# A change to a kernel

A Trainium2 kernel in raw Bass. Each change is traced through the code before it is run; then its result is given, and at the end why.

## The inputs

From the reference program:

~~~python
D_MODEL = 1024
BATCH = 1
SEQ = 1024
DEPTH = 1
DEC_BATCH = 8
DEC_SEQ = 4
PAST_LEN = 8192
PAGE_SIZE = 128
D_RG = D_MODEL
RG_BLOCKS = 8
RG_BLOCK_W = D_RG // RG_BLOCKS
RG_C = 8.0
CONV_W = 4
D_SSD = D_MODEL
SSD_HEAD_DIM = 64
SSD_HEADS = D_SSD // SSD_HEAD_DIM
SSD_GROUPS = 2
SSD_STATE = 128
SSD_CHUNK = 128
D_SSD_CONV = D_SSD + 2 * SSD_GROUPS * SSD_STATE
D_XA = D_MODEL
MEM_HEADS = 4
MEM_HEAD_DIM = D_XA // MEM_HEADS
N_MEM = 256
D_MIX = D_RG + D_SSD + D_XA
IN_SIZES = (D_RG, D_RG, D_SSD_CONV, D_SSD, SSD_HEADS, D_XA, D_XA)
D_IN = sum(IN_SIZES)
DEEPNORM_ALPHA = (2 * DEPTH) ** 0.25
DEEPNORM_BETA = (8 * DEPTH) ** -0.25
LN_EPS = 1e-5
RMS_EPS = 1e-5
kernel_name = 'hymba_style_rglru_ssd_memxattn_step'
~~~

The reference program's inputs, by name, type and shape:

~~~text
x_prompt: float32 [1, 1024, 1024]
x_sample: float32 [8, 4, 1024]
mem_prompt: float32 [1, 256, 1024]
state_rg_conv: float32 [1, 8, 3, 1024]
state_rg_h: float32 [1, 8, 1024]
state_ssd_conv: float32 [1, 8, 3, 1536]
state_ssd_h: float32 [1, 8, 16, 64, 128]
cache_mem_k: float32 [1, 8, 256, 4, 256]
cache_mem_v: float32 [1, 8, 256, 4, 256]
w_in: float32 [1, 1024, 6672]
rg_conv_w: float32 [1, 4, 1024]
rg_conv_b: float32 [1, 1024]
w_rg_a: float32 [1, 8, 128, 128]
b_rg_a: float32 [1, 1024]
w_rg_i: float32 [1, 8, 128, 128]
b_rg_i: float32 [1, 1024]
rg_lambda: float32 [1, 1024]
ssd_conv_w: float32 [1, 4, 1536]
ssd_conv_b: float32 [1, 1536]
ssd_dt_bias: float32 [1, 16]
ssd_a_log: float32 [1, 16]
ssd_d: float32 [1, 16]
ssd_norm_g: float32 [1, 1024]
w_mem_k: float32 [1, 1024, 1024]
w_mem_v: float32 [1, 1024, 1024]
w_out: float32 [1, 3072, 1024]
ln_g: float32 [1, 1024]
ln_b: float32 [1, 1024]
~~~

## The kernel

This version passes the check below. Parts that the changes do not touch are left out, as marked.

~~~python
from contextlib import ExitStack
import concourse.bass as bass
from concourse import mybir
import numpy as np
F32 = mybir.dt.float32
F32R = mybir.dt.float32r
ALU = mybir.AluOpType
ACT = mybir.ActivationFunctionType
AX = mybir.AxisListType
P = 128
D = 1024
NT = D // P
SEQ, NB, DS = 1024, 8, 4
ST = NB * DS
T = SEQ + ST
CW = T // 3
LP = SEQ - 2 * CW
K1 = 3
PADW = K1 + SEQ + NB * (K1 + DS)
CV = PADW - K1
XBC = 12
NG, HG, HD, NS = 2, 8, 64, 128
NH = NG * HG
Q = 128
NC = SEQ // Q
MH, MD, NM = 4, 256, 256
NTT = (T + P - 1) // P
ALPHA = 2.0 ** 0.25
EPS = 1e-5
UNIT = 1024
RAW, SLOTS = 3, 5
D_BCAST, D_TURN = 10, 13
HSLOTS = 5
SB = CW // 2
AHEAD = SLOTS - 1
PARTS = 4
U_RG = 0
U_ORG = U_RG + 2 * NT
U_XBC = U_ORG + 8
U_Z = U_XBC + XBC
U_OSSD = U_Z + NT
U_WK = U_OSSD + 8
U_WV = U_WK + NT
U_Q = U_WV + 8
U_XG = U_Q + NT
U_OXA = U_XG + NT
UNITS = U_OXA + 8
J_RG = 0
J_DT = J_RG + 2 * NT
J_XBC = J_DT + 1
J_Z = J_XBC + XBC
J_Q = J_Z + NT
J_XG = J_Q + NT
IN_SHAPES = dict(
# ... lines 55 to 60 left out
OUT_SHAPES = dict(
# ... lines 62 to 64 left out
class Steps:
    def __init__(self, eng, sem):
        self.eng, self.sem, self.n = eng, sem, 0
    def did(self, ins):
        ins.then_inc(self.sem, 1)
        self.n += 1
    def settle(self):
        self.eng.wait_ge(self.sem, self.n)
def sample(ap):
    return ap[:, SEQ:T].rearrange("p (b i) -> p b i", i=DS)
def padded_samples(ap):
    return ap[:, K1 + SEQ:PADW].rearrange("p (b j) -> p b j", j=K1 + DS)
def hybrid_step(nc, A, O):
    with ExitStack() as top:
        sem_names = {}
        def sem(name):
            s = top.enter_context(nc.semaphore(name))
            sem_names[name] = s
            return s
        def sb(stack, name, shape, dt=F32):
            return stack.enter_context(nc.sbuf_tensor(name, shape, dt))
# ... lines 86 to 91 left out
        ident = sb(top, "ident", [P, P])
        identr = sb(top, "identr", [P, P], F32R)
        bank = top.enter_context(nc.psum_tensor("bank", [P, 8, 512], F32))
        scratch = nc.dram_tensor("partial", [T, D], F32, kind="Internal").ap()
# ... lines 96 to 105 left out
        c_par = sb(cg, "c_par", [P, XBC, 5])
        c_state = sb(cg, "c_state", [P, XBC, NB * K1])
        d_hp = sb(cg, "d_hp", [NH, 4])
        with ExitStack() as c:
            d_w = sb(c, "d_w", [P, NT * NH])
            d_wh = sb(c, "d_wh", [P, NT * NH], F32R)
            d_wl = sb(c, "d_wl", [P, NT * NH], F32R)
            r_par = sb(c, "r_par", [P, NT, 8])
            r_der = sb(c, "r_der", [P, 3, NT])
            r_tmp = sb(c, "r_tmp", [P, 5, NT])
            r_state = sb(c, "r_state", [P, NT, NB * K1])
            r_h0 = sb(c, "r_h0", [P, NT, NB])
            r_edge = sb(c, "r_edge", [P, NT, 27])
            r_last = sb(c, "r_last", [P, NT, 9])
            r_w = sb(c, "r_w", [P, 2, 2 * P])
            r_xpad = sb(c, "r_xpad", [P, PADW + 1])
            r_u = sb(c, "r_u", [P, PADW + 1])
            r_th = sb(c, "r_th", [P, PADW + 1])
            r_v = sb(c, "r_v", [P, PADW + 1])
            r_a = sb(c, "r_a", [P, PADW + 1])
            r_t = sb(c, "r_t", [P, PADW + 1])
            r_g = sb(c, "r_g", [P, T])
        with ExitStack() as co:
            o_mh = sb(co, "o_mh", [P, 2, NT, P], F32R)
            o_ml = sb(co, "o_ml", [P, 2, NT, P], F32R)
            with ExitStack() as ca:
                o_half = sb(ca, "o_half", [P, PARTS, D // 2])
                with ExitStack() as c:
                    d_z = sb(c, "d_z", [NH, SB])
                    d_e = sb(c, "d_e", [NH, SB])
                    d_w1 = sb(c, "d_w1", [NH, SB])
                    d_lw = sb(c, "d_lw", [NH, SB])
                    d_m = sb(c, "d_m", [NH, SB])
                    d_ts = sb(c, "d_ts", [48, T])
                    d_da = sb(c, "d_da", [NH, T])
                    d_acum = sb(c, "d_acum", [NH, T])
                    d_keep = sb(c, "d_keep", [NH, Q + ST])
                    d_al = sb(c, "d_al", [NH, 16])
                    d_el = sb(c, "d_el", [NH, 16])
                    d_dg = sb(c, "d_dg", [NH, 16, NH])
                    d_ones = sb(c, "d_ones", [NH, P])
                    d_c1 = sb(c, "d_c1", [P, P])
                    d_c2 = sb(c, "d_c2", [ST, ST])
                    d_c3 = sb(c, "d_c3", [48, NH])
                z_ss = sb(ca, "z_ss", [P, NG, T])
                z_r = sb(ca, "z_r", [P, NG, NTT])
                z_one = sb(ca, "z_one", [P, 2])
                with ExitStack() as c:
                    z_t = sb(c, "z_t", [P, T])
                    z_sq = sb(c, "z_sq", [P, T])
# ... lines 156 to 208 left out
        proj_ready = sem("proj_ready")
        proj_evac = sem("proj_evac")
# ... lines 211 to 214 left out
        act_step, dve_step = sem("act_step"), sem("dve_step")
# ... lines 216 to 224 left out
        mix_hi, mix_lo = sem("mix_hi"), sem("mix_lo")
        out_ready, out_added = sem("out_ready"), sem("out_added")
        part_in = [sem(f"part_in{i}") for i in range(PARTS)]
        part_out = [sem(f"part_out{i}") for i in range(PARTS)]
        ln_in, ln_var, ln_std = sem("ln_in"), sem("ln_var"), sem("ln_std")
        d_in, d_hi, d_lo, d_last, d_decay = sem("d_in"), sem("d_hi"), sem("d_lo"), sem("d_last"), sem("d_decay")
        d_acum_ready, d_exp, d_diag, d_bcast, d_turned = (sem("d_acum_ready"), sem("d_exp"), sem("d_diag"), sem("d_bcast"),
                                                    sem("d_turned"))
        d_rows, dw_in, d_free = sem("d_rows"), sem("dw_in"), sem("d_free")
        d_block, d_evac = sem("d_block"), sem("d_evac")
        out_unit = sem("out_unit")
        lo_dve = sem("lo_dve")
        c_in, c_conv, c_tanh, c_out = sem("c_in"), sem("c_conv"), sem("c_tanh"), sem("c_out")
        k_turned, k_bcast, k_seg = sem("k_turned"), sem("k_bcast"), sem("k_seg")
        k_ea, k_exp, k_m, k_y, k_yd = sem("k_ea"), sem("k_exp"), sem("k_m"), sem("k_y"), sem("k_yd")
        k_zero, k_st, k_hd, k_stored = sem("k_zero"), sem("k_st"), sem("k_hd"), sem("k_stored")
        hs_in = [sem(f"hs_in{i}") for i in range(HSLOTS)]
        hs_out = [sem(f"hs_out{i}") for i in range(HSLOTS)]
        z_const, z_sqd, z_ssd, z_sum, z_std, z_rinv, z_g = (sem("z_const"), sem("z_sqd"), sem("z_ssd"), sem("z_sum"),
# ... lines 244 to 271 left out
        def split_ready(n):
            if n in lo_by_dve:
                return lo_dve, n - lo_by_dve[0] + 1
            return lo_done, n + 1 - (len(lo_by_dve) if n >= U_Q else 0)
        def enter_after(eng, name):
            eng.wait_ge(phase_done, 3 * phases[name])
        def end_phase(eng, name):
            eng.drain().then_inc(phase_done, 1)
            enter_after(eng, name)
        def part_source(n):
            s, half, tt = n // (2 * NTT), n % (2 * NTT) // NTT, n % NTT
            rows = slice(tt * P, min(T, tt * P + P))
            cols = slice(0, D) if s == 2 and half else slice(512 * half, 512 * half + 512)
            return (A["x_tok"] if s == 0 else scratch)[rows, cols]
# ... lines 286 to 288 left out
            def load_units(a, b):
                for n in range(a, b):
                    if n >= RAW:
                        sp.wait_ge(*split_ready(n - RAW))
                    sp.dma_start(wraw[:, n % RAW, :], A["w_stream"][n]).then_inc(unit_landed[n % RAW], 16)
# ... lines 294 to 319 left out
            def store_state(o):
                sp.wait_ge(k_hd, 2 * NC + o + 1)
                sp.dma_start(O["h_sample"][o % NB][:, 512 * (o // NB):512 * (o // NB) + 512],
                             e_h[:, o % HSLOTS, :]).then_inc(hs_out[o % HSLOTS], 16)
# ... lines 324 to 344 left out
            def load_cache(n):
                if n >= 2:
                    sp.wait_ge(b_used, n - 1)
                src = A["cache_k"][n] if n < NB else A["cache_v"][n - NB]
                sp.dma_start(b_kv[:, n % 2, :], src.rearrange("p a c -> p (a c)")).then_inc(b_in[n % 2], 16)
# ... lines 350 to 361 left out
            def lo_units(a, b):
                for n in range(a, b):
                    pool.wait_ge(hi_done, n + 1)
                    nc.gpsimd.tensor_tensor(wlo[:, n % SLOTS, :], wraw[:, n % RAW, :],
                                            whi[:, n % SLOTS, :].bitcast(F32), ALU.subtract).then_inc(lo_done, 1)
# ... lines 367 to 386 left out
        def _(pe):
            mm = nc.tensor.matmul
            def split_product(out, lh, ll, rh, rl, first, last):
                mm(out, lh, rh, start=first, stop=False)
                mm(out, lh, rl, start=False, stop=False)
                return mm(out, ll, rh, start=False, stop=last)
            def project(j, wh, wl, m, bank_free):
                for c in range(3):
                    bank_free(c)
                    for k in range(NT):
                        if j == J_RG and c == 0:
                            pe.wait_ge(x_lo, k + 1)
                        cols = slice(CW * c, CW * c + CW)
                        last = split_product(bank[0:m, 3 * (j % 2) + c, 0:CW], wh[:, k * m:(k + 1) * m],
                                             wl[:, k * m:(k + 1) * m], xh[:, k, cols], xl[:, k, cols],
                                             k == 0, k == NT - 1)
                    last.then_inc(proj_ready, 1)
            def project_unit(j, n, bank_free):
                pe.wait_ge(*split_ready(n))
                project(j, whi[:, n % SLOTS, :], wlo[:, n % SLOTS, :], P, bank_free)
            def project_all(j, n, tiles, freed, before):
                for k in range(tiles):
                    def bank_free(c):
                        if k >= 2:
                            pe.wait_ge(freed, before + 3 * (k - 2) + c + 1)
                    project_unit(j + k, n + k, bank_free)
            def out_project(s, base, after_step=lambda n: None):
# ... lines 414 to 428 left out
                for n in range(2 * NTT * s, 2 * NTT * (s + 1)):
                    tt = n % NTT
                    def begin(n):
                        pe.wait_ge(mix_lo, n + 1)
                        if n >= len(banks):
                            pe.wait_ge(out_added, n - len(banks) + 1)
# ... lines 435 to 439 left out
                    elif tt == NTT - 2:
                        begin(n)
                        begin(n + 1)
                        for j in range(4):
# ... lines 444 to 446 left out
                            last = products(n + 1, j, True)
                            last.then_inc(out_ready if j == 3 else out_unit, 1)
                    after_step(n)
            for i in range(NT):
                def x_bank_free(c):
                    if i:
                        pe.wait_ge(proj_evac, 3 * (i - 1) + c + 1)
                def g_bank_free(c):
                    if i:
                        pe.wait_ge(gate_used, 3 * (i - 1) + c + 1)
# ... lines 457 to 465 left out
                        mm(bank[:, 6 + w, 0:CV // 3], r_w[:, i % 2, w * P:(w + 1) * P], r_u[:, cols],
                           start=True, stop=True).then_inc(rg_gates, 1)
            pe.wait_ge(d_lo, 1)
            pe.wait_ge(proj_evac, 3 * NT)
            project(J_DT, d_wh, d_wl, NH, lambda c: None)
            end_phase(pe, "R")
            def ssd_prelude(n):
                if n == D_BCAST:
                    pe.wait_ge(d_diag, 1)
                    mm(bank[:, 7, 0:16 * NH], d_ones[:], d_dg[:].rearrange("p a b -> p (a b)"),
                       start=True, stop=True).then_inc(d_bcast, 1)
                if n == D_TURN:
                    pe.wait_ge(d_decay, 1)
                    pe.wait_ge(d_free, 1)
                    for k in range(NTT):
                        m = min(P, T - k * P)
                        last = nc.tensor.transpose(bank[0:m, 7, k * 48:(k + 1) * 48], d_ts[:, k * P:k * P + m],
                                                   ident[0:48, 0:48])
                    last.then_inc(d_turned, 1)
# ... lines 485 to 488 left out
            def before_scan(e, t0, q, g, mask):
# ... lines 490 to 494 left out
                nc.tensor.transpose(bank[0:q, 1, 0:P], bc[:, g, tk], ident[:])
                mm(bank[0:q, 1, P:P + q], bc[:, g, tk], bc[:, 2 + g, tk], start=True, stop=True).then_inc(k_turned, 1)
                if e:
                    pe.wait_ge(k_exp, e)
# ... lines 499 to 518 left out
            def within_chunk(q, xs, decayed):
                for h in range(HG):
                    r = HD * (h % 2)
                    last = mm(bank[r:r + HD, 5, (h // 2) * q:(h // 2 + 1) * q], xs[:, h, :], decayed[:, h, :],
                              start=True, stop=True)
                last.then_inc(k_y, 1)
# ... lines 525 to 566 left out
            def square_sums(n):
                if n == 2 * NTT:
                    pe.wait_ge(z_const, 1)
                    for g in range(NG):
                        pe.wait_ge(z_ssd, 3 * g + 3)
                        for tt in range(NTT):
                            m = min(P, T - tt * P)
                            last = mm(bank[0:m, 6, g * NTT + tt:g * NTT + tt + 1], z_ss[:, g, tt * P:tt * P + m],
                                      z_one[:, 0:1], start=True, stop=True)
                    last.then_inc(z_sum, 1)
# ... lines 577 to 602 left out
            def turn(t):
                pe.wait_ge(a_n, t + 1)
                if t:
                    pe.wait_ge(a_te, t)
                for i in range(NT):
                    last = nc.tensor.transpose(bank[:, 2 + i // 4, (i % 4) * P:(i % 4 + 1) * P],
                                               a_p[:, i // 2, (i % 2) * P:(i % 2 + 1) * P], ident[:])
                last.then_inc(a_t, 1)
            def attend(t):
                pe.wait_ge(a_te, t + 1)
                if t:
                    pe.wait_ge(a_od, t)
                for i in range(NT):
                    for m in range(2):
                        last = mm(bank[:, 4 + i // 4, (i % 4) * P:(i % 4 + 1) * P], vm[:, m, i * P:(i + 1) * P],
                                  a_pt[:, 2 * (i // 2) + m, :], start=(m == 0), stop=(m == 1))
                last.then_inc(a_o, 1)
            def sample_scores(b):
                pe.wait_ge(b_in[b % 2], 16 * (b // 2 + 1))
                for h in range(MH):
                    for d in range(2):
                        i = 2 * h + d
                        last = mm(bank[0:ST, 6 + h // 2, (h % 2) * NM:(h % 2 + 1) * NM], b_q[:, i, b * ST:(b + 1) * ST],
                                  b_kv[:, b % 2, i * NM:(i + 1) * NM], start=(b == 0 and d == 0 and h % 2 == 0),
                                  stop=(b == NB - 1 and d == 1), skip_group_check=True)
                last.then_inc(b_used, 1)
# ... lines 629 to 643 left out
            def sample_values(b):
                n = NB + b
                pe.wait_ge(b_in[n % 2], 16 * (n // 2 + 1))
                for i in range(NT):
                    for m in range(2):
                        last = mm(bank[:, 6, i * ST + b * DS:i * ST + (b + 1) * DS],
                                  b_kv[:, n % 2, m * D + i * P:m * D + (i + 1) * P],
                                  b_pt[:, 2 * (i // 2) + m, b * DS:(b + 1) * DS], start=(m == 0), stop=(m == 1))
                last.then_inc(b_used, 1)
            for k in range(NT):
                def bank_free(c):
                    if k >= 2:
                        pe.wait_ge(gate_used, 6 * NT + 3 * (k - 2) + c + 1)
# ... lines 657 to 671 left out
        def _(act):
# ... lines 673 to 675 left out
            def hi_units(upto):
                for n in range(his[0], min(upto, UNITS)):
                    act.wait_ge(unit_landed[n % RAW], 16 * (n // RAW + 1))
                    if n >= SLOTS:
                        act.wait_ge(*unit_used(n - SLOTS))
                    fn(whi[:, n % SLOTS, :], wraw[:, n % RAW, :], ACT.Copy).then_inc(hi_done, 1)
                his[0] = max(his[0], min(upto, UNITS))
            def evac(j, c, dst):
                act.wait_ge(proj_ready, 3 * j + c + 1)
                fn(dst[:, CW * c:CW * c + CW], bank[:, 3 * (j % 2) + c, 0:CW], ACT.Copy).then_inc(proj_evac, 1)
            def evac_padded(j, c, dst):
                act.wait_ge(proj_ready, 3 * j + c + 1)
                src = bank[:, 3 * (j % 2) + c, 0:CW]
                if c < 2:
                    fn(dst[:, K1 + CW * c:K1 + CW * c + CW], src, ACT.Copy).then_inc(proj_evac, 1)
                else:
                    fn(dst[:, K1 + CW * c:K1 + SEQ], src[:, 0:LP], ACT.Copy)
                    fn(padded_samples(dst)[:, :, K1:], src[:, LP:CW].rearrange("p (b i) -> p b i", i=DS),
                       ACT.Copy).then_inc(proj_evac, 1)
            def gate_thirds(j, dst):
                for c in range(3):
                    act.wait_ge(proj_ready, 3 * j + c + 1)
                    fn(dst[:, CW * c:CW * c + CW], bank[:, 3 * (j % 2) + c, 0:CW], ACT.Tanh, scale=0.5).then_inc(gate_tanh, 1)
            def softplus(turn, e, w, lw):
                act.wait_ge(sp_dve, 2 * turn + 1)
                fn(e, e, ACT.Exp).then_inc(sp_act, 1)
                act.wait_ge(sp_dve, 2 * turn + 2)
                fn(lw, w, ACT.Ln).then_inc(sp_act, 1)
            def out_steps(s, base, after_step=lambda n: None):
                part = o_full if s == 2 else o_half
                def load(n):
                    if n >= PARTS:
                        act.wait_ge(part_out[n % PARTS], 16 * (n // PARTS))
                    back = (2 * NTT,) if s < 2 or n % (2 * NTT) < NTT else (2 * NTT, NTT)
                    for b in back if s else ():
                        act.wait_ge(part_out[(n - b) % PARTS], 16 * ((n - b) // PARTS + 1))
                    src = part_source(n)
                    act.dma_start(part[0:src.shape[0], n % PARTS, 0:src.shape[1]], src).then_inc(part_in[n % PARTS], 16)
                def store(n):
                    act.wait_ge(out_added, n + 1)
                    if part_source(n).shape[1] == D:
                        act.wait_ge(ln_done, 2 * (n - 5 * NTT) + 2)
                    src = part_source(n)
                    tt = n % NTT
                    dst = O["y"][tt * P:tt * P + src.shape[0]] if src.shape[1] == D else (
                        scratch[tt * P:tt * P + src.shape[0], 512 * (n // NTT % 2):512 * (n // NTT % 2) + 512])
                    act.dma_start(dst, part[0:src.shape[0], n % PARTS, 0:src.shape[1]]).then_inc(part_out[n % PARTS], 16)
                n0 = 2 * NTT * s
                load(n0)
                if s == 2:
                    act.dma_start(o_ln[:].rearrange("p a b -> p (a b)"),
                                  A["ln"].rearrange("a b -> (a b)").partition_broadcast(P)).then_inc(ln_in, 16)
                for n in range(n0, n0 + 2 * NTT + 1):
                    q = n - n0
                    if q < 2 * NTT:
                        m = min(P, T - n % NTT * P)
                        if n >= 2:
                            act.wait_ge(out_ready, n - 1)
                        fn(o_mh[:, n % 2, :, 0:m], mix[:, :, n % NTT * P:n % NTT * P + m], ACT.Copy).then_inc(mix_hi, 1)
                    hi_units(base + (5 if q < NTT - 1 else 8 if q <= NTT else 9 if q < 2 * NTT - 1 else 12))
                    if s == 2 and q > NTT:
                        m = min(P, T - (n - 1) % NTT * P)
                        act.wait_ge(ln_var, q - NTT)
                        fn(o_mv[0:m, 2:3], o_mv[0:m, 1:2], ACT.Sqrt, bias=o_mv[0:m, 3:4]).then_inc(ln_std, 1)
                    if q >= 2:
                        store(n - 2)
                    if q < 2 * NTT - 1:
                        load(n + 1)
                    after_step(q - 1)
                store(n0 + 2 * NTT - 1)
                hi_units(base + 12)
                for i in range(PARTS):
                    act.wait_ge(part_out[i], 16 * len([n for n in range(n0 + 2 * NTT) if n % PARTS == i]))
            for k in range(NT):
                act.wait_ge(x_in[k], 16)
                fn(xh[:, k, :], mix[:, k, :], ACT.Copy).then_inc(x_hi, 1)
                if k == 0:
                    hi_units(1)
            hi_units(4)
            act.wait_ge(dw_in, 96)
            fn(d_wh[:], d_w[:], ACT.Copy).then_inc(d_hi, 1)
            softplus(0, r_tmp[:, 1, :], r_tmp[:, 2, :], r_tmp[:, 3, :])
            act.wait_ge(ident_in, 16)
            fn(identr[:], ident[:], ACT.Copy).then_inc(ident_r, 1)
            act.wait_ge(rpar_ready, 1)
            for i in range(NT):
                if i:
                    act.wait_ge(gate_mixed, i)
                for c in range(3):
                    evac_padded(J_RG + 2 * i, c, r_xpad)
                hi_units(2 * i + 5)
                gate_thirds(J_RG + 2 * i + 1, r_g)
                hi_units(2 * i + 6)
                for c in range(3):
                    cols = slice(K1 + c * (CV // 3), K1 + (c + 1) * (CV // 3))
                    for w, dst in ((0, r_th), (1, r_v)):
                        act.wait_ge(rg_gates, 6 * i + 2 * c + w + 1)
                        fn(dst[:, cols], bank[:, 6 + w, 0:CV // 3], ACT.Tanh, scale=0.5,
                           bias=r_der[:, 1 + w, i:i + 1]).then_inc(rg_tanh, 1)
                act.wait_ge(rg_tanh, 6 * i + 6)
                cols = slice(K1, K1 + CV)
                cp = r_der[:, 0, i:i + 1]
                own.did(fn(r_a[:, cols], r_th[:, cols], ACT.Exp, scale=cp, bias=cp))
                fn(r_t[:, cols], r_th[:, cols], ACT.Tanh, scale=cp, bias=cp).then_inc(rg_decay, 1)
                own.settle()
                act.wait_ge(rg_conv, i + 1)
                fn(r_xpad[:, cols], r_a[:, cols], ACT.Square).then_inc(rg_decay, 1)
                act.wait_ge(rg_s, i + 1)
                fn(r_xpad[:, cols], r_t[:, cols], ACT.Sqrt, scale=-0.25).then_inc(rg_root, 1)
            act.wait_ge(gate_mixed, NT)
            act.dma_start(O["rg_edge"], r_edge[:]).then_inc(stored, 16)
            act.dma_start(O["rg_last"], r_last[:]).then_inc(stored, 16)
            act.wait_ge(stored, 32)
            end_phase(act, "R")
            def ssd_prelude(q):
                if q == 0:
                    act.wait_ge(d_in, 64)
                    own.did(fn(s_maskr[:], d_c1[:], ACT.Copy))
                    own.did(fn(s_smaskr[:], d_c2[:], ACT.Copy))
                    own.did(fn(s_sel[:], d_c3[:].unsqueeze(2).to_broadcast([48, NH, HD]), ACT.Copy))
                    own.did(fn(s_nsel[:], d_c3[:], ACT.Copy, scale=-1.0))
                    own.did(fn(d_hp[:, 2:3], d_hp[:, 1:2], ACT.Exp))
                if 0 <= q < 6:
                    act.wait_ge(proj_ready, 3 * J_DT + q // 2 + 1)
                    if q:
                        act.wait_ge(d_block, q)
                    src = bank[0:NH, 3 * (J_DT % 2) + q // 2, SB * (q % 2):SB * (q % 2) + SB]
                    last = fn(d_z[:], src, ACT.Identity, bias=d_hp[:, 0:1])
                    last.then_inc(proj_evac, 1) if q % 2 else last.then_inc(d_evac, 1)
                    softplus(1 + q, d_e[:], d_w1[:], d_lw[:])
                if q == 7:
                    act.wait_ge(d_acum_ready, NC + 1)
                    fn(s_acs[0:NH, :], d_acum[:], ACT.Copy).then_inc(d_hi, 1)
                    act.wait_ge(d_last, 1)
                    fn(d_el[:], d_al[:], ACT.Exp).then_inc(d_exp, 1)
                if q == 8:
                    act.wait_ge(d_rows, 1)
                    fn(d_ts[32:48, :], d_da[:], ACT.Exp).then_inc(d_decay, 1)
            out_steps(0, U_ORG, ssd_prelude)
            end_phase(act, "O0")
# ... lines 816 to 828 left out
            def exponentials(e, q, decays, scores, factors):
                act.wait_ge(k_seg, e + 1)
                if 2 <= e < 2 * NC or e > 2 * NC:
                    act.wait_ge(k_y, e - 1 if q == Q else e)
                fn(decays, scores, ACT.Exp).then_inc(k_exp, 1)
                act.wait_ge(k_bcast, e + 1)
                if e:
                    act.wait_ge(k_yd, e)
                fn(factors, bank[:, 7, 0:4 * q].rearrange("p (t i) -> p t i", t=4), ACT.Exp).then_inc(k_ea, 1)
# ... lines 838 to 855 left out
            def deviations(q):
                if q == 0:
                    act.wait_ge(z_sum, 1)
                    act.wait_ge(z_const, 2)
                    sums = bank[:, 6, 0:NG * NTT].rearrange("p (g t) -> p g t", g=NG)
                    fn(z_r[:, :, 0:NC], sums[:, :, 0:NC], ACT.Sqrt, scale=1.0 / (4 * P), bias=z_one[:, 1:2]).then_inc(z_std, 1)
                    fn(z_r[0:ST, :, NC:NTT], sums[0:ST, :, NC:NTT], ACT.Sqrt, scale=1.0 / (4 * P),
                       bias=z_one[0:ST, 1:2]).then_inc(z_std, 1)
# ... lines 864 to 878 left out
            for k in range(NT):
                for c in range(3):
                    evac(J_Q + k, c, mix[:, k, :])
                hi_units(U_Q + k + 5)
            def exps(src, mx, sm, dst, ready):
                for h in range(MH):
                    last = fn(dst[:, h, :], src(h), ACT.Exp, scale=MD ** -0.5, bias=mx[:, h:h + 1],
                              accum_out=sm[:, h:h + 1])
                    if h < MH - 1:
                        own.did(last)
                last.then_inc(ready, 1)
# ... lines 890 to 907 left out
                    fn(b_pt[:].rearrange("p a b -> p (a b)"), bank[:, 7, 0:NT * ST], ACT.Copy).then_inc(b_te, 1)
            end_phase(act, "X")
            out_steps(2, U_OXA)
            end_phase(act, "O2")
        @block.vector
        def _(dve):
            own = Steps(dve, dve_step)
            tt_, ts_, stt = nc.vector.tensor_tensor, nc.vector.tensor_scalar, nc.vector.scalar_tensor_tensor
            copy = nc.vector.tensor_copy
            def softplus(turn, z, e, w, lw, m, out):
                stt(e, z, -1.0, z, ALU.mult, ALU.min).then_inc(sp_dve, 1)
                dve.wait_ge(sp_act, 2 * turn + 1)
                ts_(w, e, 1.0, None, ALU.add).then_inc(sp_dve, 1)
                dve.wait_ge(sp_act, 2 * turn + 2)
                for step in (lambda: ts_(w, w, -1.0, None, ALU.add),
                             lambda: ts_(m, w, 0.0, None, ALU.is_equal),
                             lambda: tt_(w, w, m, ALU.add),
                             lambda: nc.vector.reciprocal(w, w),
                             lambda: tt_(w, e, w, ALU.mult),
                             lambda: tt_(lw, lw, w, ALU.mult),
                             lambda: tt_(m, m, e, ALU.mult),
                             lambda: tt_(lw, lw, m, ALU.add),
                             lambda: stt(out, z, 0.0, lw, ALU.max, ALU.add)):
                    own.did(step())
                    own.settle()
            def convolve(src, dst, w, b, ready):
                own.did(ts_(dst[:, K1:PADW], src[:, 0:CV], w(0), b, ALU.mult, ALU.add))
                for k in range(1, 4):
                    own.settle()
                    last = stt(dst[:, K1:PADW], src[:, k:k + CV], w(k), dst[:, K1:PADW], ALU.mult, ALU.add)
                    if k < 3:
                        own.did(last)
                last.then_inc(ready, 1)
            def edges(dst, src):
                copy(dst[:, 0:3], src[:, SEQ:SEQ + K1])
                copy(dst[:, 3:27].rearrange("p (b j) -> p b j", j=K1), padded_samples(src)[:, :, DS:DS + K1])
            def fill_history(dst, state):
                own.did(copy(padded_samples(dst)[:, :, 0:K1], state.rearrange("p (b j) -> p b j", j=K1)))
            def gate_thirds(j, n, buf, kept=None):
                for c in range(3):
                    dve.wait_ge(gate_tanh, 3 * n + c + 1)
                    cols = slice(CW * c, CW * c + CW)
                    if c == 2 and kept is not None:
                        own.did(stt(kept, buf[:, SEQ:T], 1.0, bank[:, 3 * (j % 2) + c, LP:CW], ALU.add, ALU.mult))
                        cols = slice(CW * c, SEQ)
                    stt(buf[:, cols], buf[:, cols], 1.0, bank[:, 3 * (j % 2) + c, 0:cols.stop - cols.start], ALU.add,
                        ALU.mult).then_inc(gate_used, 1)
                dve.wait_ge(gate_used, 3 * n + 3)
            def out_steps(s, after_step=lambda q: None, before_first=lambda: None):
                n0 = 2 * NTT * s
                part = o_full if s == 2 else o_half
                banks = out_banks[s]
                if s == 2:
                    own.did(nc.vector.memset(o_mv[:, 3:4], EPS))
                for n in range(n0, n0 + 2 * NTT + 1):
                    if n < n0 + 2 * NTT:
                        m = min(P, T - n % NTT * P)
                        dve.wait_ge(mix_hi, n + 1)
                        tt_(o_ml[:, n % 2, :, 0:m], mix[:, :, n % NTT * P:n % NTT * P + m],
                            o_mh[:, n % 2, :, 0:m].bitcast(F32), ALU.subtract).then_inc(mix_lo, 1)
                    if n == n0:
                        after_step(-1)
                        continue
                    r = n - 1
                    if r == n0:
                        before_first()
                    m = min(P, T - r % NTT * P)
                    full = s == 2 and r - n0 >= NTT
                    dve.wait_ge(out_ready, r + 1)
                    dve.wait_ge(part_in[r % PARTS], 16 * (r // PARTS + 1))
                    row = part[0:m, r % PARTS, :]
                    half = row[:, 512:D] if full else row[:, 0:512]
                    bk = banks[r % len(banks)]
                    if s == 0:
                        last = stt(half, half, ALPHA, bank[0:m, bk, :], ALU.mult, ALU.add)
                    elif s == 1:
                        own.did(stt(half, bank[0:m, bk[0], :], z_r[0:m, 0, r % NTT:r % NTT + 1], half, ALU.mult, ALU.add))
                        own.settle()
                        last = stt(half, bank[0:m, bk[1], :], z_r[0:m, 1, r % NTT:r % NTT + 1], half, ALU.mult, ALU.add)
                    else:
                        last = tt_(half, half, bank[0:m, bk, :], ALU.add)
                    last.then_inc(out_added, 1)
                    after_step(r - n0)
                    if not full:
                        continue
                    dve.wait_ge(out_added, r + 1)
                    own.did(nc.vector.bn_stats(o_st[0:m, 0, :], row[:, 0:512]))
                    own.did(nc.vector.bn_stats(o_st[0:m, 1, :], row[:, 512:D]))
                    own.settle()
                    nc.vector.bn_aggr(o_mv[0:m, 0:2], o_st[0:m].rearrange("p a b -> p (a b)")).then_inc(ln_var, 1)
                    dve.wait_ge(ln_std, r - n0 - NTT + 1)
                    own.did(nc.vector.reciprocal(o_mv[0:m, 2:3], o_mv[0:m, 2:3]))
                    own.settle()
                    ts_(row, row, o_mv[0:m, 0:1], o_mv[0:m, 2:3], ALU.subtract, ALU.mult).then_inc(ln_norm, 1)
                    dve.wait_ge(ln_norm, r - 5 * NTT + 1)
            def lo_unit(n):
                dve.wait_ge(hi_done, n + 1)
                tt_(wlo[:, n % SLOTS, :], wraw[:, n % RAW, :], whi[:, n % SLOTS, :].bitcast(F32),
                    ALU.subtract).then_inc(lo_dve, 1)
            for k in range(NT):
                dve.wait_ge(x_hi, k + 1)
                tt_(xl[:, k, :], mix[:, k, :], xh[:, k, :].bitcast(F32), ALU.subtract).then_inc(x_lo, 1)
            dve.wait_ge(d_hi, 1)
            tt_(d_wl[:], d_w[:], d_wh[:].bitcast(F32), ALU.subtract).then_inc(d_lo, 1)
            dve.wait_ge(rpar_in, 48)
            own.did(ts_(r_tmp[:, 0, :], r_par[:, :, 7], -1.0, None, ALU.mult))
            own.did(ts_(r_der[:, 1, :], r_par[:, :, 5], 0.5, None, ALU.mult))
            own.did(ts_(r_der[:, 2, :], r_par[:, :, 6], 0.5, None, ALU.mult))
            own.did(nc.vector.memset(r_xpad[:, 0:K1], 0.0))
            own.settle()
            softplus(0, *(r_tmp[:, i, :] for i in range(5)), r_der[:, 0, :])
            ts_(r_der[:, 0, :], r_der[:, 0, :], -4.0, None, ALU.mult).then_inc(rpar_ready, 1)
            for i in range(NT):
                fill_history(r_xpad, r_state[:, i, :])
                own.settle()
                dve.wait_ge(proj_evac, 3 * i + 3)
                edges(r_edge[:, i, :], r_xpad)
                convolve(r_xpad, r_u, lambda k: r_par[:, i, k:k + 1], r_par[:, i, 4:5], rg_conv)
                gate_thirds(J_RG + 2 * i + 1, i, r_g)
                dve.wait_ge(rg_conv, i + 1)
# ... lines 1028 to 1030 left out
                dve.wait_ge(rg_decay, 2 * i + 2)
                stt(r_t[:, cols], r_xpad[:, cols], 1.0, r_t[:, cols], ALU.add, ALU.mult).then_inc(rg_s, 1)
                dve.wait_ge(rg_root, i + 1)
                own.settle()
# ... lines 1035 to 1043 left out
                stt(mix[:, i, 0:SEQ], r_th[:, K1:K1 + SEQ], 0.5, r_g[:, 0:SEQ], ALU.mult, ALU.mult)
                stt(sample(mix[:, i, :]), padded_samples(r_th)[:, :, K1:], 0.5, sample(r_g), ALU.mult,
                    ALU.mult).then_inc(gate_mixed, 1)
            end_phase(dve, "R")
            def ssd_prelude(q):
                r = "p (c i) -> p c i"
                if q == -1:
                    own.did(nc.vector.memset(d_ts[:], 0.0))
                    own.did(nc.vector.memset(s_acs[:].bitcast(F32), 0.0))
                    own.did(nc.vector.memset(d_ones[:], 1.0))
                    own.settle()
                elif q < 6:
                    dve.wait_ge(*((proj_evac, 3 * NT + q // 2 + 1) if q % 2 else (d_evac, q // 2 + 1)))
                    cols = slice(SB * q, SB * q + SB)
                    softplus(1 + q, d_z[:], d_e[:], d_w1[:], d_lw[:], d_m[:], d_ts[0:NH, cols])
                    ts_(d_da[:, cols], d_ts[0:NH, cols], d_hp[:, 2:3], -1.0, ALU.mult, ALU.mult).then_inc(d_block, 1)
                elif q == 6:
                    dve.wait_ge(d_block, 6)
                    dve.wait_ge(d_in, 64)
                    for k in range(NTT):
                        m = min(P, T - k * P)
                        keep = d_keep[:, 0:Q] if k < NC else d_keep[:, Q:Q + ST]
                        nc.vector.tensor_tensor_scan(d_acum[:, k * P:k * P + m], keep, d_da[:, k * P:k * P + m], 0.0,
                                                     ALU.mult, ALU.add).then_inc(d_acum_ready, 1)
                    dve.wait_ge(d_acum_ready, NTT)
                    own.did(copy(d_al[:, 0:NC], d_acum[:, 0:SEQ].rearrange(r, i=Q)[:, :, Q - 1]))
                    own.settle()
                    copy(d_al[:, NC:16], sample(d_acum)[:, :, DS - 1]).then_inc(d_last, 1)
                elif q == 7:
                    dve.wait_ge(d_last, 1)
                    for cols, al, i in ((slice(0, SEQ), d_al[:, 0:NC], Q), (slice(SEQ, T), d_al[:, NC:16], DS)):
                        last = tt_(d_da[:, cols].rearrange(r, i=i), al.unsqueeze(2).to_broadcast([NH, 8, i]),
                                   d_acum[:, cols].rearrange(r, i=i), ALU.subtract)
                        if i == Q:
                            own.did(last)
                    last.then_inc(d_rows, 1)
                    dve.wait_ge(d_hi, 2)
                    own.did(tt_(s_acs[32:48, :], d_acum[:], s_acs[0:NH, :].bitcast(F32), ALU.subtract))
                    dve.wait_ge(d_exp, 1)
                    dve.wait_ge(ident_in, 16)
                    tt_(d_dg[:], ident[0:NH, 0:NH].unsqueeze(1).to_broadcast([NH, 16, NH]),
                        d_el[:].unsqueeze(2).to_broadcast([NH, 16, NH]), ALU.mult).then_inc(d_diag, 1)
                elif q == D_BCAST + 2:
                    dve.wait_ge(d_bcast, 1)
                    copy(s_dec[:].rearrange("p a b -> p (a b)"), bank[:, 7, 0:16 * NH]).then_inc(d_free, 1)
                elif q == D_TURN + 1:
                    dve.wait_ge(d_turned, 1)
                    own.did(copy(s_tok[:, 0:NC, :].rearrange("p a b -> p (a b)"), bank[:, 7, 0:NC * 48]))
                    own.did(copy(s_tok[0:ST, NC, :], bank[0:ST, 7, NC * 48:NTT * 48]))
            out_steps(0, ssd_prelude)
# ... lines 1094 to 1097 left out
            def finish_xbc(k):
                dve.wait_ge(c_tanh, k + 1)
                dst = mix[:, k, :] if k < NT else bc[:, k - NT, :]
                y = c_y[:, k % 2]
                stt(dst[:, 0:SEQ], c_t[:, K1:K1 + SEQ], 1.0, y[:, K1:K1 + SEQ], ALU.add, ALU.mult)
                stt(sample(dst), padded_samples(c_t)[:, :, K1:], 1.0, padded_samples(y)[:, :, K1:], ALU.add,
                    ALU.mult).then_inc(c_out, 1)
            for k in range(XBC):
# ... lines 1106 to 1108 left out
                own.settle()
                dve.wait_ge(proj_evac, 3 * (NT + 1 + k) + 3)
                edges(c_edge[:, k, :], c_xpad)
                convolve(c_xpad, c_y[:, k % 2], lambda i: c_par[:, k, i:i + 1], c_par[:, k, 4:5], c_conv)
# ... lines 1113 to 1115 left out
            end_phase(dve, "C")
            nc.vector.memset(k_h[:], 0.0).then_inc(k_zero, 1)
            def decays(e, tt, q, g, xs, xd, bt, L, by_sequence=None):
                dve.wait_ge(k_turned, e + 1)
                if 2 <= e < 2 * NC:
# ... lines 1121 to 1152 left out
            def new_state(n, h, col, g, bk):
                dve.wait_ge(k_st, n + 1)
                hv = h.rearrange("p (h d) -> p h d", h=HG)
                own.did(tt_(hv, hv, s_dec[:, col, HG * g:HG * g + HG].unsqueeze(2).to_broadcast([P, HG, HD]), ALU.mult))
                own.settle()
                tt_(h, h, bank[:, bk, :], ALU.add).then_inc(k_hd, 1)
            def finish_step(e):
                g = e % 2
                outputs(e, (e // 2) * Q, Q, g, k_EA[:], k_t[:])
                if e >= 2:
                    dve.wait_ge(k_hd, e - 1)
                else:
                    dve.wait_ge(k_zero, 1)
                new_state(e, k_h[:, 512 * g:512 * g + 512], e // 2, g, 6)
# ... lines 1167 to 1184 left out
            def channel_gain(k):
                dve.wait_ge(z_sqd, k + 1)
                ts_(mix[:, k, :], mix[:, k, :], s_cp[:, k, 1:2], None, ALU.mult).then_inc(z_g, 1)
# ... lines 1188 to 1194 left out
            def inverse_rms():
                dve.wait_ge(z_std, 2)
                own.did(nc.vector.reciprocal(z_r[:, :, 0:NC], z_r[:, :, 0:NC]))
                own.did(nc.vector.reciprocal(z_r[0:ST, :, NC:NTT], z_r[0:ST, :, NC:NTT]))
                own.settle()
# ... lines 1200 to 1212 left out
            def attn_out(t):
                dve.wait_ge(a_o, t + 1)
                copy(mix[:, :, t * P:(t + 1) * P].rearrange("p (a b) i -> p a b i", a=2),
                     bank[:, 4:6, :].rearrange("p a (b i) -> p a b i", i=P)).then_inc(a_od, 1)
            def maxima(out, scores, ready):
                own.did(nc.vector.tensor_reduce(out.rearrange("p (a b) -> p a b", a=2),
                                                scores.rearrange("p a (b m) -> p a b m", m=NM), AX.X, ALU.max))
                own.settle()
                ts_(out, out, -(MD ** -0.5), None, ALU.mult).then_inc(ready, 1)
# ... lines 1222 to 1247 left out
OFFSETS = dict(rg_x=0, rg_gate=D, xbc=2 * D, z=2 * D + XBC * P, dt=3 * D + XBC * P, q=3 * D + XBC * P + NH)
OFFSETS["xa_gate"] = OFFSETS["q"] + D
def tiles_of_channels(a):
    n, c = a.shape
    return a.reshape(n, c // P, P).transpose(2, 1, 0)
def lay_out(i):
    w_in, w_out, w_k, w_v = i["w_in"][0], i["w_out"][0], i["w_mem_k"][0], i["w_mem_v"][0]
    def channel_unit(w, c):
        return w[:, c:c + P].reshape(NT, P, P).transpose(1, 0, 2).reshape(P, UNIT)
    def token_unit(w, half, j):
        return w[2 * P * j:2 * P * (j + 1), 512 * half:512 * half + 512].reshape(2, P, 512).transpose(1, 0, 2).reshape(P, UNIT)
# ... lines 1259 to 1300 left out
def kernel(**inputs):
# ... lines 1302 to 1305 left out
    A = {k: nc.dram_tensor(f"in_{k}", s, F32, kind="ExternalInput").ap() for k, s in IN_SHAPES.items()}
    O = {k: nc.dram_tensor(f"out_{k}", s, F32, kind="ExternalOutput").ap() for k, s in OUT_SHAPES.items()}
# ... lines 1308 to 1310 left out
    def tokens(a):
        return a.transpose(2, 1, 0).reshape(a.shape[2], -1)
# ... lines 1313 to 1322 left out
~~~

## The check

Each version is built for the chip and then run in the instruction-level simulator with its race detector on. The run must end, and the outputs must be finite and agree with the reference within bounds. A version can fail by a data race, a semaphore race, a deadlock, NaN or inf, wrong values, a read of memory that it has not written, or a refusal by the build. The simulator fills memory that was never written with NaN and refuses most reads of bytes that still belong to an earlier tile.

## Change 1, to the kernel above

~~~diff
--- before.py
+++ after.py
@@ -31,7 +31,6 @@
 RAW, SLOTS = 3, 5
 D_BCAST, D_TURN = 10, 13
 HSLOTS = 5
-SB = CW // 2
 AHEAD = SLOTS - 1
 PARTS = 4
 U_RG = 0
@@ -112,7 +111,7 @@
             d_wl = sb(c, "d_wl", [P, NT * NH], F32R)
             r_par = sb(c, "r_par", [P, NT, 8])
             r_der = sb(c, "r_der", [P, 3, NT])
-            r_tmp = sb(c, "r_tmp", [P, 5, NT])
+            r_tmp = sb(c, "r_tmp", [P, 4, NT])
             r_state = sb(c, "r_state", [P, NT, NB * K1])
             r_h0 = sb(c, "r_h0", [P, NT, NB])
             r_edge = sb(c, "r_edge", [P, NT, 27])
@@ -131,19 +130,15 @@
             with ExitStack() as ca:
                 o_half = sb(ca, "o_half", [P, PARTS, D // 2])
                 with ExitStack() as c:
-                    d_z = sb(c, "d_z", [NH, SB])
-                    d_e = sb(c, "d_e", [NH, SB])
-                    d_w1 = sb(c, "d_w1", [NH, SB])
-                    d_lw = sb(c, "d_lw", [NH, SB])
-                    d_m = sb(c, "d_m", [NH, SB])
                     d_ts = sb(c, "d_ts", [48, T])
                     d_da = sb(c, "d_da", [NH, T])
                     d_acum = sb(c, "d_acum", [NH, T])
                     d_keep = sb(c, "d_keep", [NH, Q + ST])
                     d_al = sb(c, "d_al", [NH, 16])
                     d_el = sb(c, "d_el", [NH, 16])
-                    d_dg = sb(c, "d_dg", [NH, 16, NH])
-                    d_ones = sb(c, "d_ones", [NH, P])
+                    d_lw = sb(c, "d_lw", [NH, T])
+                    d_dg = d_lw[:, 0:16 * NH].rearrange("p (a b) -> p a b", b=NH)
+                    d_ones = d_lw[:, 16 * NH:16 * NH + P]
                     d_c1 = sb(c, "d_c1", [P, P])
                     d_c2 = sb(c, "d_c2", [ST, ST])
                     d_c3 = sb(c, "d_c3", [48, NH])
@@ -231,7 +226,6 @@
         d_acum_ready, d_exp, d_diag, d_bcast, d_turned = (sem("d_acum_ready"), sem("d_exp"), sem("d_diag"), sem("d_bcast"),
                                                     sem("d_turned"))
         d_rows, dw_in, d_free = sem("d_rows"), sem("dw_in"), sem("d_free")
-        d_block, d_evac = sem("d_block"), sem("d_evac")
         out_unit = sem("out_unit")
         lo_dve = sem("lo_dve")
         c_in, c_conv, c_tanh, c_out = sem("c_in"), sem("c_conv"), sem("c_tanh"), sem("c_out")
@@ -472,7 +466,7 @@
             def ssd_prelude(n):
                 if n == D_BCAST:
                     pe.wait_ge(d_diag, 1)
-                    mm(bank[:, 7, 0:16 * NH], d_ones[:], d_dg[:].rearrange("p a b -> p (a b)"),
+                    mm(bank[:, 7, 0:16 * NH], d_ones, d_lw[:, 0:16 * NH],
                        start=True, stop=True).then_inc(d_bcast, 1)
                 if n == D_TURN:
                     pe.wait_ge(d_decay, 1)
@@ -696,9 +690,10 @@
                 for c in range(3):
                     act.wait_ge(proj_ready, 3 * j + c + 1)
                     fn(dst[:, CW * c:CW * c + CW], bank[:, 3 * (j % 2) + c, 0:CW], ACT.Tanh, scale=0.5).then_inc(gate_tanh, 1)
-            def softplus(turn, e, w, lw):
+            def softplus_exp(turn, e):
                 act.wait_ge(sp_dve, 2 * turn + 1)
                 fn(e, e, ACT.Exp).then_inc(sp_act, 1)
+            def softplus_log(turn, w, lw):
                 act.wait_ge(sp_dve, 2 * turn + 2)
                 fn(lw, w, ACT.Ln).then_inc(sp_act, 1)
             def out_steps(s, base, after_step=lambda n: None):
@@ -754,7 +749,8 @@
             hi_units(4)
             act.wait_ge(dw_in, 96)
             fn(d_wh[:], d_w[:], ACT.Copy).then_inc(d_hi, 1)
-            softplus(0, r_tmp[:, 1, :], r_tmp[:, 2, :], r_tmp[:, 3, :])
+            softplus_exp(0, r_tmp[:, 1, :])
+            softplus_log(0, r_tmp[:, 2, :], r_tmp[:, 3, :])
             act.wait_ge(ident_in, 16)
             fn(identr[:], ident[:], ACT.Copy).then_inc(ident_r, 1)
             act.wait_ge(rpar_ready, 1)
@@ -795,14 +791,15 @@
                     own.did(fn(s_sel[:], d_c3[:].unsqueeze(2).to_broadcast([48, NH, HD]), ACT.Copy))
                     own.did(fn(s_nsel[:], d_c3[:], ACT.Copy, scale=-1.0))
                     own.did(fn(d_hp[:, 2:3], d_hp[:, 1:2], ACT.Exp))
-                if 0 <= q < 6:
-                    act.wait_ge(proj_ready, 3 * J_DT + q // 2 + 1)
-                    if q:
-                        act.wait_ge(d_block, q)
-                    src = bank[0:NH, 3 * (J_DT % 2) + q // 2, SB * (q % 2):SB * (q % 2) + SB]
-                    last = fn(d_z[:], src, ACT.Identity, bias=d_hp[:, 0:1])
-                    last.then_inc(proj_evac, 1) if q % 2 else last.then_inc(d_evac, 1)
-                    softplus(1 + q, d_e[:], d_w1[:], d_lw[:])
+                    act.wait_ge(mix_lo, 2)
+                    for c in range(3):
+                        act.wait_ge(proj_ready, 3 * J_DT + c + 1)
+                        fn(d_ts[0:NH, CW * c:CW * c + CW], bank[0:NH, 3 * (J_DT % 2) + c, 0:CW], ACT.Identity,
+                           bias=d_hp[:, 0:1]).then_inc(proj_evac, 1)
+                if q == 1:
+                    softplus_exp(1, d_da[:])
+                if q == 2:
+                    softplus_log(1, d_acum[:], d_lw[:])
                 if q == 7:
                     act.wait_ge(d_acum_ready, NC + 1)
                     fn(s_acs[0:NH, :], d_acum[:], ACT.Copy).then_inc(d_hi, 1)
@@ -914,19 +911,15 @@
             own = Steps(dve, dve_step)
             tt_, ts_, stt = nc.vector.tensor_tensor, nc.vector.tensor_scalar, nc.vector.scalar_tensor_tensor
             copy = nc.vector.tensor_copy
-            def softplus(turn, z, e, w, lw, m, out):
+            def softplus_begin(z, e):
                 stt(e, z, -1.0, z, ALU.mult, ALU.min).then_inc(sp_dve, 1)
+            def softplus_add(turn, e, w):
                 dve.wait_ge(sp_act, 2 * turn + 1)
                 ts_(w, e, 1.0, None, ALU.add).then_inc(sp_dve, 1)
+            def softplus_end(turn, z, e, w, lw, out):
                 dve.wait_ge(sp_act, 2 * turn + 2)
-                for step in (lambda: ts_(w, w, -1.0, None, ALU.add),
-                             lambda: ts_(m, w, 0.0, None, ALU.is_equal),
-                             lambda: tt_(w, w, m, ALU.add),
-                             lambda: nc.vector.reciprocal(w, w),
-                             lambda: tt_(w, e, w, ALU.mult),
-                             lambda: tt_(lw, lw, w, ALU.mult),
-                             lambda: tt_(m, m, e, ALU.mult),
-                             lambda: tt_(lw, lw, m, ALU.add),
+                for step in (lambda: stt(w, w, -1.0, e, ALU.add, ALU.subtract),
+                             lambda: tt_(lw, lw, w, ALU.subtract),
                              lambda: stt(out, z, 0.0, lw, ALU.max, ALU.add)):
                     own.did(step())
                     own.settle()
@@ -1015,7 +1008,10 @@
             own.did(ts_(r_der[:, 2, :], r_par[:, :, 6], 0.5, None, ALU.mult))
             own.did(nc.vector.memset(r_xpad[:, 0:K1], 0.0))
             own.settle()
-            softplus(0, *(r_tmp[:, i, :] for i in range(5)), r_der[:, 0, :])
+            z, e, w, lw = (r_tmp[:, i, :] for i in range(4))
+            softplus_begin(z, e)
+            softplus_add(0, e, w)
+            softplus_end(0, z, e, w, lw, r_der[:, 0, :])
             ts_(r_der[:, 0, :], r_der[:, 0, :], -4.0, None, ALU.mult).then_inc(rpar_ready, 1)
             for i in range(NT):
                 fill_history(r_xpad, r_state[:, i, :])
@@ -1050,15 +1046,19 @@
                 if q == -1:
                     own.did(nc.vector.memset(d_ts[:], 0.0))
                     own.did(nc.vector.memset(s_acs[:].bitcast(F32), 0.0))
-                    own.did(nc.vector.memset(d_ones[:], 1.0))
                     own.settle()
-                elif q < 6:
-                    dve.wait_ge(*((proj_evac, 3 * NT + q // 2 + 1) if q % 2 else (d_evac, q // 2 + 1)))
-                    cols = slice(SB * q, SB * q + SB)
-                    softplus(1 + q, d_z[:], d_e[:], d_w1[:], d_lw[:], d_m[:], d_ts[0:NH, cols])
-                    ts_(d_da[:, cols], d_ts[0:NH, cols], d_hp[:, 2:3], -1.0, ALU.mult, ALU.mult).then_inc(d_block, 1)
+                elif q == 0:
+                    dve.wait_ge(proj_evac, 3 * NT + 3)
+                    softplus_begin(d_ts[0:NH, :], d_da[:])
+                elif q == 1:
+                    softplus_add(1, d_da[:], d_acum[:])
+                elif q == 3:
+                    softplus_end(1, d_ts[0:NH, :], d_da[:], d_acum[:], d_lw[:], d_ts[0:NH, :])
+                elif q == 4:
+                    own.did(nc.vector.memset(d_ones, 1.0))
+                    own.did(ts_(d_da[:], d_ts[0:NH, :], d_hp[:, 2:3], -1.0, ALU.mult, ALU.mult))
+                    own.settle()
                 elif q == 6:
-                    dve.wait_ge(d_block, 6)
                     dve.wait_ge(d_in, 64)
                     for k in range(NTT):
                         m = min(P, T - k * P)
@@ -1081,7 +1081,7 @@
                     own.did(tt_(s_acs[32:48, :], d_acum[:], s_acs[0:NH, :].bitcast(F32), ALU.subtract))
                     dve.wait_ge(d_exp, 1)
                     dve.wait_ge(ident_in, 16)
-                    tt_(d_dg[:], ident[0:NH, 0:NH].unsqueeze(1).to_broadcast([NH, 16, NH]),
+                    tt_(d_dg, ident[0:NH, 0:NH].unsqueeze(1).to_broadcast([NH, 16, NH]),
                         d_el[:].unsqueeze(2).to_broadcast([NH, 16, NH]), ALU.mult).then_inc(d_diag, 1)
                 elif q == D_BCAST + 2:
                     dve.wait_ge(d_bcast, 1)
~~~

### Trace

1. Hunks in order.
 - Constant `SB` goes.
 - `r_tmp` goes from 5 rows to 4.
 - `d_z, d_e, d_w1, d_lw, d_m` of `[NH, SB]` go. A new `d_lw` of `[NH, T]` comes after `d_el`, with `d_dg` as its columns 0:256 and `d_ones` as its columns 256:384.
 - Semaphores `d_block` and `d_evac` go.
 - The PE broadcast matmul takes `d_ones` and `d_lw[:, 0:16 * NH]`.
 - ACT `softplus` splits in two, and turn 0 calls both halves.
 - ACT prelude: q=0 waits `mix_lo` 2 and copies three thirds of banks 0..2 into `d_ts`; the Exp is at q=1 and the Ln at q=2.
 - DVE `softplus` splits in three, with a new correction formula.
 - DVE turn 0 calls the three parts.
 - DVE prelude: work at q=0, 1, 3, 4; the `d_ones` memset moves to q=4; the `d_block` wait at q=6 goes.
 - The `d_dg` writer drops `[:]`.

2. Space and addresses. Five times 176*4 is 3520 bytes; `d_dg` 1024 and `d_ones` 512 make 5056 removed, against 4224 added. The total shrinks. Do the moved buffers land on memory that another phase still uses? Before the d buffers stand `o_mh` 8192, `o_ml` 8192 and `o_half` 8192, so `d_ts` now starts 24576 bytes into the stack, `d_da` at 28800, `d_acum` at 33024 and `d_keep` at 37248. The R buffers that share the region add up to 6240 + 6*4336 + 4224 = 36480 with the smaller `r_tmp`, and end close to that. The DMA targets `d_keep`, `d_c1`, `d_c2`, `d_c3` therefore lie above the R buffers, even if their loads start early. `d_ts`, `d_da` and `d_acum` are written only after `end_phase(..., "R")`, which waits for all three engines. The region is safe.

3. Turn 0. DVE settles `r_tmp[:, 0, :]`, then `softplus_begin` writes row 1 and makes `sp_dve` 1. ACT waits 1, does Exp, `sp_act` 1. DVE waits 1, writes row 2, `sp_dve` 2. ACT does Ln into row 3, `sp_act` 2. DVE waits 2 and ends with a settle after each step. Rows 0..3 are all that the printed calls name. The DVE read of its own row 2 is ordered through ACT's wait and `sp_act` 2.

4. The formula. `stt(w, w, -1.0, e, ALU.add, ALU.subtract)` gives (w-1)-e, the rounding error made by 1+e. `tt_(lw, lw, w, ALU.subtract)` gives ln(w) + (e-(w-1)). Is it accurate enough? The exact first-order term is divided by w, which lies in [1, 2], and the numerator is at most about 6e-8, so what is lost is of that size only when e is large. For tiny e, w is 1, the result is ln(1)+e, which is e. The former division and zero mask are not needed, and the last line adds max(z, 0). The values hold.

5. ACT q=0 against the DVE memset of `d_ts`. `after_step(q - 1)` with q=0 runs on ACT at n=1. DVE at n=0 issues `mix_lo` 1, then `after_step(-1)`: memset `d_ts`, memset `s_acs`, `own.settle()`. At n=1 it issues the subtract that makes `mix_lo` 2. So `act.wait_ge(mix_lo, 2)` is met only after the settled memset; a wait for 1 would not have been enough. Can the wait deadlock? DVE needs `mix_hi` 2, which ACT issues at n=1 before its `after_step(0)`, with no `out_ready` wait while n < 2. No cycle.

6. DVE q=0. It comes after `out_added` 1, which needs `out_ready` 1; PE needs `mix_lo` 1 and its weight units. ACT's `hi_units(base + 5)` comes before its new wait, so those units are not held back by it. Details of `products` and `unit_used` are left out, and they are not altered. DVE then waits `proj_evac` 27: R gave 24 and the three new evacuations give 25, 26, 27. Formerly odd q gave the same three, so the C-phase count `3 * (NT + 1 + k) + 3` still starts from 27. The columns 0:352, 352:704, 704:1056 cover T, and each third fits its bank. `begin` reads all of `d_ts[0:NH]` and writes `d_da`.

7. Turn 1 counts. `begin` makes `sp_dve` 3; ACT q=1 waits 2*1+1 = 3, Exp in place in `d_da`, `sp_act` 3. DVE q=1 waits 3, writes `d_acum`, `sp_dve` 4. ACT q=2 waits 4, writes `d_lw`, `sp_act` 4. DVE q=3 waits 4. Does the step interleaving stall? ACT's `after_step(1)` is at n=2, after `store(0)` which needs `out_added` 1, issued before DVE q=0. DVE at its n=2 needs `mix_hi` 3, issued by ACT at the start of n=2, after `out_ready` 1. ACT's `after_step(2)` at n=3 follows `store(1)`, needing `out_added` 2, issued before DVE q=1. DVE q=3 is at its n=4, needing `mix_hi` 5, which ACT issues after its n=3 work. Each wait points backward. Only one engine increments each of these semaphores.

8. Reuse of the scratch. q=3 ends each operation with a settle; the last writes `d_ts[0:NH]` over its own input with the same pattern, and reads `d_lw`. Could the aliased `d_ones` memset at q=4 hit an unfinished read of `d_lw`? The settle after the last `stt` closes that. `d_da` is overwritten at q=4 from settled `d_ts`, and its earlier reader, the first step of q=3, is settled too. `d_hp[:, 2:3]` is written by ACT ahead of the evacuations in ACT's FIFO, and DVE waited for `proj_evac` 27 and `sp_act` 4.

9. q=6. The removed wait `d_block` 6 protected reads of `d_da`. The new `own.settle()` at q=4 covers them. The scan then overwrites `d_acum`, whose scratch readers are finished: ACT's Ln before `sp_act` 4, DVE's steps by settles.

10. Broadcast. `d_dg` is written at q=7 into columns 0:256, after the settled softplus, and `d_ones` holds 1.0 in 256:384 without overlap. PE waits `d_diag`, which comes after both. Operands are `[16, 128]` and `[16, 256]` fp32 in SBUF, giving 256 columns of one bank; the flat slice equals the flattened `d_dg`.

11. PSUM. Banks 0..2 are now read by ACT earlier, all in one step. `out_banks` and part of `out_project` are left out; the former code read those banks until q=5 during the same output products, so the read window only shortens. DVE's prelude no longer waits on a part of a bank. The Trainium skill's PSUM page says different banks do not collide.

12. Removed names: `SB`, `d_block`, `d_evac`, `d_m` and `d_z` have no use left in the printed lines after the diff.

13. Weighing: no fault was found. The riskiest access is ACT's write to `d_ts` beside DVE's memset, and `act.wait_ge(mix_lo, 2)` after the settled memset closes it. Next is the `d_ones` memset inside `d_lw`, closed by the settle of q=3. The forecast is a pass, with the left-out lines as the remaining doubt.

Verdict before the run: it passes the check (chance of passing: 90 in 100).

### Result

The version passed the check.

## Why change 1 passed

A near version failed with a data race:

~~~text
RaceCondition: Single-core race (core 0)
WRITE(d_ts) without proper synchronization with prior op WRITE(d_ts) which is DVE instruction #181, but this WRITE is only synchronized with DVE instructions through #179.
Prior Instruction I-9722 : DVE Memset out=[dt.float32@d_ts_set:[[1056, 48], [1, 1056]]] mode=Const constant=0  update:S[dve_step]++1
Current Instruction I-8220 : ACT Activation wait:S[proj_ready]>=49 out=[dt.float32@d_ts_set:[[1056, 16], [1, 352]]] in=[dt.float32@bank_set:[[4096, 16], [1, 352]], dt.float32@d_hp_set:[[4, 16], [1, 1]], 1, 0] func=ActivationFunctionType.Identity  update:S[proj_evac]++1
~~~

From that version to this one:

~~~diff
--- before.py
+++ after.py
@@ -792,4 +792,5 @@
                     own.did(fn(s_nsel[:], d_c3[:], ACT.Copy, scale=-1.0))
                     own.did(fn(d_hp[:, 2:3], d_hp[:, 1:2], ACT.Exp))
+                    act.wait_ge(mix_lo, 2)
                     for c in range(3):
                         act.wait_ge(proj_ready, 3 * J_DT + c + 1)
~~~

The place most easily broken is ACT's new write `fn(d_ts[0:NH, CW * c:CW * c + CW], ...)` beside DVE's `nc.vector.memset(d_ts[:], 0.0)`. Before the change ACT wrote `d_z`, and only DVE wrote `d_ts` in these early steps, so DVE's own settles ordered the memset. Now two engines write the same bytes, and `proj_ready` comes from PE, which says nothing about the memset.

The near version lacked `act.wait_ge(mix_lo, 2)`. Its message names the pair: the DVE Memset of `d_ts`, which updates `dve_step`, and the ACT Identity activation into `d_ts`, 16 partitions by 352 columns, waiting only on `proj_ready`>=49. ACT was synchronized with DVE through #179 and the memset is #181.

With the line, ACT waits for the second `mix_lo`. DVE issues that subtract at n=1, after `after_step(-1)` ended in `own.settle()`, which waits for the memset's `dve_step` increment. The first `mix_lo` precedes the memset and would not do.

The rule, from the code and the message: a write by another engine needs a wait on something that follows the first write's completion. The architecture page agrees that engines synchronize only through semaphores. What the race would leave in `d_ts` on a chip was not run.

The trace in hindsight. The forecast was right. Step 5 decided it: it found the memset beside ACT's write and showed why the count must be 2.

Step 6: "`begin` reads all of `d_ts[0:NH]` and writes `d_da`" is true, after `proj_evac` 27 = 24 + 3. The 49 in the message fits 3 * 16 + 0 + 1.

Step 2 recounts: 3520 + 1024 + 512 = 5056 removed, 4224 added. Its R total of 36480 recounts from the printed shapes; when the DMA loads start is in left-out lines, and the step does not rest on it.

Steps 6 and 11 leave `products`, `unit_used` and `out_banks` open; the pass settles these for the simulator. The accuracy in step 4 is settled within the check's bounds.

To carry over. When a change makes one engine write a buffer that another engine clears, check that the writer waits on an increment that follows the clear's completion, such as the clear's own or one issued after the clear has been settled, and count which increment that is.
